# Head section reworked: modulation units in plain group order, zero-padded rows for the two broadcasts, and filler matmuls to keep the tensor engine busy

A Trainium2 kernel in raw Bass, reviewed for correctness before it was run.

## The reference

~~~python
import math
import jax, jax.numpy as jnp
from jax import lax
import numpy as np
D_MODEL = 1024
BATCH = 1
SEQ = 256
DEPTH = 2
N_MIXERS = 2
N_EVEN = (DEPTH + 1) // 2
N_ODD = DEPTH // 2
N_MOD = 6
POOL_WINDOWS = (2, 4, 8, 16)
N_POOL_GROUPS = len(POOL_WINDOWS)
POOL_GROUP_DIM = D_MODEL // N_POOL_GROUPS
N_HEADS = 8
HEAD_DIM = D_MODEL // (2 * N_HEADS)
V_HEAD_DIM = 2 * HEAD_DIM
LAMBDA_VEC_INIT_STD = 0.1
N_BUCKETS = 32
MAX_DISTANCE = 128
Q_BLOCK = 128
D_FF = ((8 * D_MODEL // 3 + 255) // 256) * 256
N_EXPERTS = 8
TOP_K = 2
D_FF_EXPERT = 7 * D_MODEL // 2
EPS = 1e-6
kernel_name = "hybrid_pool_diffattn_moe_trunk"
def rms_norm(x, g):
    xf = x.astype(jnp.float32)
    y = xf * lax.rsqrt(jnp.mean(xf * xf, axis=-1, keepdims=True) + EPS)
    return (y * g.astype(jnp.float32)).astype(x.dtype)
def pool_mixer(h, w_grp, scale):
    B, S, D = h.shape
    hf = h.reshape(B, S, N_POOL_GROUPS, POOL_GROUP_DIM).astype(jnp.float32)
    cs = jnp.cumsum(hf, axis=1)
    count = jnp.arange(1, S + 1, dtype=jnp.float32)
    outs = []
    for g, w in enumerate(POOL_WINDOWS):
        csg = cs[:, :, g]
        lag = jnp.pad(csg, ((0, 0), (w, 0), (0, 0)))[:, :S]
        mean = (csg - lag) / jnp.minimum(count, float(w))[None, :, None]
        outs.append(mean - hf[:, :, g])
    pooled = jnp.stack(outs, axis=2).astype(h.dtype)
    mixed = jnp.einsum('bsgc,gce->bsge', pooled, w_grp)
    return mixed.reshape(B, S, D) * scale
def rel_bucket(q_pos, k_pos):
    n = jnp.maximum(q_pos[:, None] - k_pos[None, :], 0)
    max_exact = N_BUCKETS // 2
    nf = jnp.maximum(n, 1).astype(jnp.float32)
    large = max_exact + (jnp.log(nf / max_exact) / math.log(MAX_DISTANCE / max_exact)
                         * (N_BUCKETS - max_exact)).astype(jnp.int32)
    large = jnp.minimum(large, N_BUCKETS - 1)
    return jnp.where(n < max_exact, n, large)
def diff_attention(h, w_qkv, w_o, subln_g, lam_vecs, rel_bias, lambda_init):
    B, S, D = h.shape
    q, k, v = jnp.split(h @ w_qkv, 3, axis=-1)
    q = q.reshape(B, S, N_HEADS, 2, HEAD_DIM) * (HEAD_DIM ** -0.5)
    k = k.reshape(B, S, N_HEADS, 2, HEAD_DIM)
    v = v.reshape(B, S, N_HEADS, V_HEAD_DIM)
    lv = lam_vecs.astype(jnp.float32)
    lam = jnp.exp(jnp.sum(lv[0] * lv[1])) - jnp.exp(jnp.sum(lv[2] * lv[3])) + lambda_init
    n_blk = S // Q_BLOCK
    q_blocks = q.reshape(B, n_blk, Q_BLOCK, N_HEADS, 2, HEAD_DIM).transpose(1, 0, 2, 3, 4, 5)
    k_pos = jnp.arange(S)
    def attend(args):
        q_blk, blk = args
        q_pos = blk * Q_BLOCK + jnp.arange(Q_BLOCK)
        bias = rel_bias[rel_bucket(q_pos, k_pos)].astype(jnp.float32).transpose(2, 0, 1)
        s = jnp.einsum('bqhcd,bkhcd->bhcqk', q_blk, k).astype(jnp.float32) + bias[None, :, None]
        s = jnp.where(k_pos[None, :] <= q_pos[:, None], s, -jnp.inf)
        p = jax.nn.softmax(s, axis=-1)
        a = p[:, :, 0] - lam * p[:, :, 1]
        return jnp.einsum('bhqk,bkhe->bqhe', a.astype(v.dtype), v)
    o = lax.map(attend, (q_blocks, jnp.arange(n_blk)))
    o = o.transpose(1, 0, 2, 3, 4).reshape(B, S, N_HEADS, V_HEAD_DIM)
    o = rms_norm(o, subln_g) * (1.0 - lambda_init)
    return o.reshape(B, S, D) @ w_o
def swiglu(t, w_gu, w_down):
    g, u = jnp.split(t @ w_gu, 2, axis=-1)
    return (jax.nn.silu(g) * u) @ w_down
def moe_swiglu(h, w_router, w_gu, w_down):
    B, S, D = h.shape
    t = h.reshape(-1, D)
    logits = (t @ w_router).astype(jnp.float32)
    top_val, top_idx = lax.top_k(logits, TOP_K)
    top_w = jax.nn.softmax(top_val, axis=-1)
    gates = jnp.sum(jax.nn.one_hot(top_idx, N_EXPERTS, dtype=jnp.float32) * top_w[..., None], axis=1)
    out = jnp.zeros_like(t)
    for e in range(N_EXPERTS):
        out = out + gates[:, e:e + 1].astype(t.dtype) * swiglu(t, w_gu[e], w_down[e])
    return out.reshape(B, S, D)
def setup_inputs(seed: int = 0) -> dict:
    key = jax.random.key(seed)
    ks = jax.random.split(key, 17)
    f32 = jnp.float32
    D = D_MODEL
    nrm = lambda k, shape, fan_in: jax.random.normal(k, shape, f32) * (fan_in ** -0.5)
    return {
        "x": jax.random.normal(ks[0], (BATCH, SEQ, D), f32),
        "c": jax.random.normal(ks[1], (BATCH, D), f32),
        "w_mod": nrm(ks[2], (DEPTH, D, N_MOD * D), D) * 0.5,
        "b_mod": 0.01 * jax.random.normal(ks[3], (DEPTH, N_MOD * D), f32),
        "norm_g": 1.0 + 0.05 * jax.random.normal(ks[4], (DEPTH, 4, D), f32),
        "pool_w": nrm(ks[5], (N_EVEN, N_POOL_GROUPS, POOL_GROUP_DIM, POOL_GROUP_DIM), POOL_GROUP_DIM),
        "pool_scale": 1.0 + 0.1 * jax.random.normal(ks[6], (N_EVEN, D), f32),
        "w_qkv": nrm(ks[7], (N_ODD, D, 3 * D), D),
        "w_o": nrm(ks[8], (N_ODD, D, D), D),
        "subln_g": 1.0 + 0.05 * jax.random.normal(ks[9], (N_ODD, V_HEAD_DIM), f32),
        "lambda_vecs": LAMBDA_VEC_INIT_STD * jax.random.normal(ks[10], (N_ODD, 4, HEAD_DIM), f32),
        "rel_bias": 0.5 * jax.random.normal(ks[11], (N_BUCKETS, N_HEADS), f32),
        "ffn_w_gu": nrm(ks[12], (N_EVEN, D, 2 * D_FF), D),
        "ffn_w_down": nrm(ks[13], (N_EVEN, D_FF, D), D_FF),
        "w_router": nrm(ks[14], (N_ODD, D, N_EXPERTS), D),
        "moe_w_gu": nrm(ks[15], (N_ODD, N_EXPERTS, D, 2 * D_FF_EXPERT), D),
        "moe_w_down": nrm(ks[16], (N_ODD, N_EXPERTS, D_FF_EXPERT, D), D_FF_EXPERT),
    }
def reference(x, c, w_mod, b_mod, norm_g, pool_w, pool_scale, w_qkv, w_o, subln_g,
              lambda_vecs, rel_bias, ffn_w_gu, ffn_w_down, w_router, moe_w_gu, moe_w_down):
    mod_all = jnp.einsum('bd,lde->lbe', jax.nn.silu(c), w_mod) + b_mod[:, None]
    for i in range(DEPTH):
        j = i // 2
        shift1, scale1, gate1, shift2, scale2, gate2 = jnp.split(mod_all[i], N_MOD, axis=-1)
        h = rms_norm(x, norm_g[i, 0]) * (1.0 + scale1[:, None]) + shift1[:, None]
        if i % N_MIXERS == 0:
            y = pool_mixer(h, pool_w[j], pool_scale[j])
        else:
            lambda_init = 0.8 - 0.6 * math.exp(-0.3 * i)
            y = diff_attention(h, w_qkv[j], w_o[j], subln_g[j], lambda_vecs[j], rel_bias, lambda_init)
        x = x + gate1[:, None] * rms_norm(y, norm_g[i, 1])
        h = rms_norm(x, norm_g[i, 2]) * (1.0 + scale2[:, None]) + shift2[:, None]
        if i % 2 == 0:
            y = swiglu(h, ffn_w_gu[j], ffn_w_down[j])
        else:
            y = moe_swiglu(h, w_router[j], moe_w_gu[j], moe_w_down[j])
        x = x + gate2[:, None] * rms_norm(y, norm_g[i, 3])
    return x
_drawn_inputs = setup_inputs
def setup_inputs(seed=0):
    import zlib
    import numpy as np
    out = dict(_drawn_inputs(seed))
    spreads = {}
    factors = {}
    for name, (base, spread) in spreads.items():
        noise = np.random.default_rng([zlib.crc32(name.encode()), seed]).standard_normal(out[name].shape)
        drawn = base * np.exp(spread * noise) if base else spread * noise
        out[name] = __import__('jax').numpy.asarray(drawn.astype(out[name].dtype))
    for name, factor in factors.items():
        out[name] = (out[name] * factor).astype(out[name].dtype)
    return out
~~~

## The kernel before

This version passed the check below.

Parts that the change does not touch are left out, as marked.

~~~python
import math
from contextlib import ExitStack
import numpy as np
import concourse.bass as bass
from concourse import mybir
from concourse.alu_op_type import AluOpType as ALU
ACT = mybir.ActivationFunctionType
AX_X = mybir.AxisListType.X
F32 = mybir.dt.float32
F32R = mybir.dt.float32r
BF16 = mybir.dt.bfloat16
I32 = mybir.dt.int32
U32 = mybir.dt.uint32
P = 128
D = 1024
S = 256
T = S // P
KC = D // P
EPS = 1e-6
N_MOD = 6
WINDOWS = (2, 4, 8, 16)
NH = 8
HD = 64
N_BUCKETS = 32
MAX_DISTANCE = 128
FF = 2816
NE = 8
FE = 3584
LAMBDA_INIT = 0.8 - 0.6 * math.exp(-0.3 * 1)
NEG = -3.0e38
RAW = 6
SPL = 3
UNIT = 2048
FC = 256
NCF = FF // FC
FCE = 1792
NCE = FE // FCE
UNIT_E = FCE
RING = 16
HEAD_ORDER = (1, 0, 4, 3)
HEAD = [(1, 0), (1, 1), (1, 2), (1, 3), (0, 0), (0, 1), (2, 0), (0, 2), (2, 1), (0, 3), (2, 2), (2, 3),
        (4, 0), (4, 1), (4, 2), (4, 3), (3, 0), (3, 1), (3, 2), (3, 3)]
HEAD_BANK = {1: 1, 0: 0, 4: 0, 3: 1}
WIDE = 6
def summed(r):
    return sum(g != 2 for g, _ in HEAD[:r + 1])
FFN_MODS = [[], [(1, 0, 0), (1, 0, 1)], [(1, 0, 2), (1, 0, 3)], [(1, 1, 0), (1, 1, 1)], [(1, 1, 2), (1, 1, 3)],
            [(0, 5, 0), (0, 5, 1)], [(0, 5, 2), (0, 5, 3)], [(1, 2, 0), (1, 2, 1)], [(1, 2, 2), (1, 2, 3), (1, 3, 0)],
            [(1, 3, 1), (1, 3, 2), (1, 3, 3)]]
QKV_MODS = [[], [(1, 4, 0), (1, 4, 1)], [(1, 4, 2), (1, 4, 3)], [(1, 5, 0), (1, 5, 1)], [(1, 5, 2), (1, 5, 3)], []]
QKV_ORDER = (4, 0, 1, 2, 3, 5)
R_FFN, Q_FFN = len(HEAD), 0
# ... lines 53 to 56 left out
HT_PARTS = KC
EDGE = max(WINDOWS)
MIX_ORDER = (1, 0)
BAND = P + EDGE
# ... lines 61 to 66 left out
FFN_STEPS, R_LAST_DOWN, Q_LAST_DOWN, N_QKV_MODS = ffn_steps()
R_QKV, Q_QKV = R_LAST_DOWN + 1, Q_LAST_DOWN + 1
R_GROUP = [R_QKV + 2 * g + sum(len(m) for m in QKV_MODS[:g]) for g in range(6)]
R_WO, Q_WO = R_GROUP[5] + 2, Q_QKV + 12
R_MOE, Q_MOE = R_WO + 4, Q_WO + 4
PRE = 16
STEP = 24
EXPERT_UNITS = STEP * NCE
CAP = 96
ROUNDS = 3
GROUPS = CAP // 32
BLOCKS = FCE // P
PIECES = UNIT_E // 256
QUARTER = FCE // 4
assert EXPERT_UNITS % RING == 0 and CAP % 32 == 0
ROW = [[0, 1, 2, 3, 4, 5], [6, 0, 1, 2, 3, 4]]
ROW_ORDER = [[2, 5], [3, 2, 4, 5]]
ROW_BANK = [[None, None, 2, None, None, 2], [None, None, 0, 2, 6, 6]]
ROW_GAIN = {2: 1, 4: 2, 5: 3}
# ... lines 86 to 88 left out
IN_HALVES = [6, 7, 8, 12, 13, 14, 15]
Y2, X3 = (10, 12), (11, 13)
SCATTER_BANK = ((2, 3, 4, 5), (0, 1, 6, 7))
def row_rank(l, g):
    return sum(len(order) for order in ROW_ORDER[:l]) + ROW_ORDER[l].index(g) + 1
def done_rank(l, g):
    return sum((b % 3 == 0) == (g % 3 == 0)
               for a in range(l + 1) for b in ROW_ORDER[a] if row_rank(a, b) <= row_rank(l, g))
# ... lines 97 to 127 left out
def build_trunk(nc, x, c, w_mod, b_mod, norm_g, pool_w, pool_scale, w_qkv, w_o, subln_g, lambda_vecs,
                rel_bias, ffn_w_gu, ffn_w_down, w_router, moe_w_gu, moe_w_down,
                consts_in, pool_in, onehot_in, out):
    bias_dram = nc.dram_tensor("bias_by_distance", (NH, S + P), F32, kind="Internal").ap()
    bias_rows = nc.dram_tensor("bias_by_query", (P, NH, S + P), F32, kind="Internal").ap()
    h_dram = nc.dram_tensor("expert_input", (S, D), F32, kind="Internal").ap()
    choice_dram = [nc.dram_tensor(f"choice{i}", (P, 2 * T), F32, kind="Internal").ap() for i in range(ROUNDS)]
    acc_dram = [nc.dram_tensor(f"expert_sum{i}", (S + P, D), F32, kind="Internal").ap() for i in range(ROUNDS)]
    with ExitStack() as ctx:
        def sb(name, shape, dt=F32):
            return ctx.enter_context(nc.sbuf_tensor(name, shape, dt))
        def sem(name):
            return ctx.enter_context(nc.semaphore(name))
        def early(name, shape, dt=F32):
            return before_experts.enter_context(nc.sbuf_tensor(name, shape, dt))
        sb("pad0", [P, 32])
        raw = sb("raw", [P, RAW, UNIT])
        with ExitStack() as at_first:
            ring_w = at_first.enter_context(nc.sbuf_tensor("ring_w", [P, 2 * SPL, UNIT], F32))
# ... lines 147 to 150 left out
        with ExitStack() as at_first:
            turned_in = at_first.enter_context(nc.sbuf_tensor("turned_in", [P, D], F32))
            turned_act = at_first.enter_context(nc.sbuf_tensor("turned_act", [P, 2, GROUPS * QUARTER], F32))
        thi = sb("thi", [P, UNIT], F32R)
        tlo = sb("tlo", [P, UNIT], F32R)
        with ExitStack() as at_first:
            act_in = at_first.enter_context(nc.sbuf_tensor("act_in", [P, GROUPS * QUARTER], F32))
# ... lines 158 to 237 left out
        onehot = scr[0:N_BUCKETS, 3584:3840]
        relb = scr[0:N_BUCKETS, 3840:3848]
        bias_row = scr[0:NH, 3848:3848 + S + P]
        lamv = scr[:, 4352:4608].rearrange("p (v d) -> p v d", v=4)
        lamj = scr[:, 4608:4672]
        mcol = scr[0:9 * KC, 4672:4672 + P]
        shift_c = gain[:, 0, 0:KC]
        hv = tmp[:, 0:UNIT]
        hv3 = hv.rearrange("p (k s) -> p k s", k=KC)
        wide_src = tmp[0:1, 0:2 * D]
        qk_t = scr[:, 0:4096].rearrange("p (m s) -> p m s", m=2 * NH)
        vs = scr[:, 4096:6144].rearrange("p (t e) -> p t e", t=T)
        ht32 = scr[:, 0:2048].rearrange("p (k s) -> p k s", k=KC)
        moe_out = scr[:, 2048:4096].rearrange("p (t d) -> p t d", t=T)
        y_rows = scr[:, 4096:4096 + 256 * GROUPS]
        chosen = scr[:, 4864:5376]
        chosen_t = chosen.rearrange("p (s i t) -> p i t s", i=2, t=T)
        choice = scr[:, 5376:6144].rearrange("p (g s) -> p g s", g=GROUPS)
        hg = hs[:, 0, 0:256 * GROUPS]
# ... lines 257 to 261 left out
        ps = ctx.enter_context(nc.psum_tensor("ps", [P, 8, 512], F32))
        def bank(b, n=512):
            return ps[:, b, 0:n]
        VALUE_BANK = (5, 5, 5, 5, 5, 6, 7, 5)
        def head_row(g):
            i = HEAD_ORDER.index(g)
            return rows[:, 3, 256 * i:256 * i + 256]
        def head_slot(r):
            i = r - RAW
            if 0 <= i < WIDE:
# ... lines 272 to 299 left out
        c_loaded = sem("c_loaded")
        consts_loaded = sem("consts_loaded")
        more_consts_loaded = sem("more_consts_loaded")
        pool_loaded = [sem(f"pool_loaded{i}") for i in range(2)]
        small_loaded = sem("small_loaded")
        lam_loaded = sem("lam_loaded")
        pool_placed = sem("pool_placed")
        subln_loaded = sem("subln_loaded")
        wr_loaded = sem("wr_loaded")
        scale_loaded = sem("scale_loaded")
        gain_loaded = [sem(f"gain_loaded{i}") for i in range(2)]
        bmod_loaded = [sem(f"bmod_loaded{i}") for i in range(4)]
        first_gain_loaded = sem("first_gain_loaded")
        wide_ps = sem("wide_ps")
        wide_ready = sem("wide_ready")
        head_copied = sem("head_copied")
        first_hi = sem("first_hi")
        first_lo = sem("first_lo")
        mcol_loaded = sem("mcol_loaded")
        cols_ps = sem("cols_ps")
        cols_ready = sem("cols_ready")
        col_ps = sem("col_ps")
        col_step = sem("col_step")
        col_ready = sem("col_ready")
        m1_ps = sem("m1_ps")
        pooled_done = sem("pooled_done")
        ht_v = sem("ht_v")
        rows_zeroed = sem("rows_zeroed")
        zeros_ready = sem("zeros_ready")
        silu_ready = sem("silu_ready")
        gemv = sem("gemv")
        row_ps = sem("row_ps")
        row_done = sem("row_done")
        shift_done = sem("shift_done")
        gated = sem("gated")
# ... lines 335 to 425 left out
        stored = sem("stored")
        ring_loaded = [raw_loaded[(R_MOE + i) % RAW] for i in range(RAW)] + slot_loaded
        def loads_at(m):
            i = m % RING
            return 16 * (m // RING + 1) + (raw_loads(R_MOE + i) - 32 if i < RAW else 32 * (i < RAW + WIDE))
        block = ctx.enter_context(nc.Block())
        @block.sync
        def _(sp):
            def load(r, rounds, halves):
                if 2 <= r < RAW + WIDE:
                    _, landed, n = head_slot(r - 2)
                    sp.wait_ge(landed, n)
                if RAW + WIDE <= r < R_FFN + RAW:
                    u = r - RAW - WIDE if r < 2 * RAW + WIDE else r - RAW
                    if HEAD[u][0] == 2:
                        sp.wait_ge(gate_done, u + 1 - summed(u))
                    else:
                        sp.wait_ge(head_done, summed(u))
                if r >= R_FFN + RAW:
                    sp.wait_ge(unit_done, finished(r - RAW))
                dst, landed, _ = head_slot(r)
                for view, src in halves(dst):
                    sp.dma_start(view, src).then_inc(landed, 16)
            def mod_unit(l, g, pair):
                def halves(dst):
                    for kk in range(2):
# ... lines 452 to 498 left out
            def experts(ps_no):
                u0 = ps_no * NE * EXPERT_UNITS
                def unit(m, e, later, last, src):
                    i = m % RING
                    if ps_no == 0 and m < RING and not last:
# ... lines 504 to 509 left out
                        elif i == RAW + 1 + 2 * SPL:
                            sp.wait_ge(gated, 2 * T + 2)
                        elif i == RAW + 2 + 2 * SPL:
                            sp.wait_ge(h_ready, 4 * T)
# ... lines 514 to 564 left out
        @block.gpsimd
        def _(pool):
            pool.dma_start(mcol[0:6 * KC, :], b_mod[0, :].rearrange("(r j) -> r j", j=P)).then_inc(mcol_loaded, 16)
            for i in range(3):
                pool.dma_start(mcol[(6 + i) * KC:(7 + i) * KC, :],
                               norm_g[i // 2, 2 * (i % 2), :].rearrange("(r j) -> r j", j=P)).then_inc(mcol_loaded, 16)
            pool.dma_start(consts[:, 0:2, :], consts_in[:, 0:2 * P].rearrange("p (i s) -> p i s", i=2)).then_inc(consts_loaded, 16)
            pool.dma_start(relb, rel_bias).then_inc(small_loaded, 16)
            pool.dma_start(onehot, onehot_in).then_inc(small_loaded, 16)
            pool.dma_start(wide_src[:, 0:D], pool_scale[0:1, :]).then_inc(scale_loaded, 16)
            pool.dma_start(wide_src[:, D:2 * D], norm_g[0, 1:2, :]).then_inc(first_gain_loaded, 16)
            pool.memset(rows[:, 2, :], 0.0).then_inc(rows_zeroed, 1)
            pool.wait_ge(rows_zeroed, 1)
            pool.dma_start(rows[0:1, 2, :], b_mod[0:1, 2 * D:3 * D]).then_inc(bmod_loaded[0], 16)
            pool.memset(bias_row[:, S:S + P], NEG).then_inc(dist_ready, 1)
            pool.memset(minus_half[:, :], -0.5).then_inc(half_ready, 1)
            pool.memset(rows[:, 5, :], 0.0).then_inc(rows_zeroed, 1)
            pool.wait_ge(rows_zeroed, 2)
            pool.dma_start(rows[0:1, 5, :], b_mod[0:1, 5 * D:6 * D]).then_inc(bmod_loaded[1], 16)
            def next_gain(i, before):
                pool.wait_ge(row_done, done_rank(*before))
                pool.dma_start(gain[:, i % 2, :], norm_g[i // 4, i % 4, :].partition_broadcast(P)).then_inc(gain_loaded[i % 2], 16)
            def inverse_roots(i, col):
                for t in range(T):
# ... lines 589 to 598 left out
            inverse_roots(0, 0)
            pool.wait_ge(wide_ready, 1)
            pool.wait_ge(pool_loaded[1], 16)
            for ch in range(2):
# ... lines 603 to 636 left out
            for pair in range(4):
                pool.wait_ge(omse_ready, pair + 1)
                o4 = oss[:, 2 * pair:2 * pair + 2, :].rearrange("p h t -> p (h t)")
                pool.tensor_tensor(o4, o4, minus_half[:, 0:4], ALU.pow).then_inc(orstd_ready, 1)
            pool.wait_ge(o_ps, NH)
            pool.dma_start(gain[:, 0, :], norm_g[1, 2, :].partition_broadcast(P)).then_inc(gain_loaded[0], 16)
            next_gain(7, (1, 2))
            pool.wait_ge(unit_done, finished(R_WO + 3))
# ... lines 645 to 714 left out
        def _(act):
# ... lines 716 to 720 left out
            def square_x(i, t):
                if i == 0:
                    act.wait_ge(x_loaded, 16)
                else:
                    act.wait_ge(x_done, T * (i - 1) + t + 1)
                act.activation(ysb[:, t, :], xs[:, t, :], ACT.Square, scale=D ** -0.5,
                               accum_out=ss[:, 4 * i + t:4 * i + t + 1]).then_inc(ss_ready, 1)
# ... lines 728 to 743 left out
            act.activation(silu_c[:, :], silu_c[:, :], ACT.Silu).then_inc(silu_ready, 1)
            def copy_wide(i, b, dst):
                act.wait_ge(wide_ps, i + 1)
                act.copy(dst.rearrange("p (h d) -> p h d", h=2), ps[:, b:b + 2, :]).then_inc(wide_ready, 1)
            for t in range(T):
                square_x(0, t)
            act.wait_ge(cols_ps, 1)
            act.copy(cols[:, :, :], ps[:, 6, 0:9 * KC].rearrange("p (i k) -> p i k", k=KC)).then_inc(cols_ready, 1)
            act.wait_ge(dist_ps, 1)
            act.activation(bias_row[:, 0:S], ps[0:NH, 5, 0:S], ACT.Copy, scale=HD ** 0.5).then_inc(dist_ready, 1)
            for t in range(T):
                normalize_tile(0, t)
            copy_wide(0, 2, rows[:, 6, :])
            copy_wide(1, 2, gain[:, 1, :])
            head_sum(1)
            act.wait_ge(col_ready, 1)
            for b in range(4):
                act.wait_ge(pooled_ps, b + 1)
                for k in (2 * b, 2 * b + 1):
                    act.activation(pooled_t[:, k, :], ps[:, 4 + b, (k % 2) * S:(k % 2) * S + S], ACT.Copy,
                                   scale=modc[:, 0, k:k + 1]).then_inc(pooled_ready, 1)
            square_mixed(1)
            head_sum(0)
            square_mixed(0)
            square_x(1, 0)
            square_x(1, 1)
            normalize_tile(1, 0)
            normalize_tile(1, 1)
            head_sum(4)
            act.wait_ge(gate_done, 4)
            act.wait_ge(head_done, summed(RAW + WIDE - 1))
            head_sum(3)
            def first_high(k):
# ... lines 777 to 825 left out
            def square_residual(t):
                act.wait_ge(tile_half, 3 * t + 2)
                act.activation(ysb[:, t, 0:512], xs[:, t, 0:512], ACT.Square, scale=D ** -0.5,
                               accum_out=ss_half[:, X2[t] - Y1[0]:X2[t] - Y1[0] + 1])
                act.wait_ge(x_done, T + t + 1)
                act.activation(ysb[:, t, 512:D], xs[:, t, 512:D], ACT.Square, scale=D ** -0.5,
                               accum_out=ss[:, X2[t]:X2[t] + 1]).then_inc(ss_ready, 1)
# ... lines 833 to 881 left out
            def at_copy(h):
                act.wait_ge(at_ps, h + 1)
                if h >= 6:
                    act.wait_ge(o_ps, h - 1)
                act.copy(att_at[h % 2], bank(4, 384)).then_inc(at_ready, 1)
            def o_copy(h):
                act.wait_ge(o_ps, h + 1)
# ... lines 889 to 925 left out
            def square_sum():
                act.wait_ge(x_done, T * 2 + 1)
                act.activation(ysb[:, 0, :], xs[:, 0, :], ACT.Square, scale=D ** -0.5,
                               accum_out=ss[:, X3[0]:X3[0] + 1]).then_inc(ss_ready, 1)
# ... lines 930 to 936 left out
            def square_sum_halves():
                act.wait_ge(tile_half, 3 * T + 2)
                act.activation(ysb[:, 1, 0:512], xs[:, 1, 0:512], ACT.Square, scale=D ** -0.5,
                               accum_out=ss_half[:, X3[1] - Y1[0]:X3[1] - Y1[0] + 1])
                act.wait_ge(x_done, T * 2 + 2)
                act.activation(ysb[:, 1, 512:D], xs[:, 1, 512:D], ACT.Square, scale=D ** -0.5,
                               accum_out=ss[:, X3[1]:X3[1] + 1]).then_inc(ss_ready, 1)
# ... lines 944 to 949 left out
            def turned(t, b):
                act.wait_ge(ht_ps, 4 * 2 + 2 * t + b + 1)
                act.copy(ht32[:, 4 * b:4 * b + 4, t * P:t * P + P],
                         bank(2 * t + b).rearrange("p (k s) -> p k s", k=4)).then_inc(ht32_ready, 1)
            square_projected()
            square_sum()
            square_projected_halves()
            for b in range(2):
                turned(0, b)
            act.wait_ge(row_done, done_rank(1, 4))
            turned_shift()
            parts_copied(0, bank(4, P))
# ... lines 962 to 970 left out
            def experts(ps_no):
                q0, j0, n0 = Q_MOE + ps_no * NE * EXPERT_UNITS, ps_no * NE, ps_no * NE * NCE
                b0 = ps_no * (NE - 1)
                def gathered_left():
                    act.wait_ge(g_ps, 1)
                    act.activation(g_t[:, 0:4, 0:CAP], by_slot(bank(3)), ACT.Copy).then_inc(g_hi, 1)
                def silu(n, used):
                    act.wait_ge(unit_used, used)
# ... lines 979 to 1030 left out
        def _(dve):
# ... lines 1032 to 1042 left out
            def gemv_unit(r, l, g, cols, n, rounds=0, ro=0, no=0):
                dve.wait_ge(raw_loaded[r % RAW], raw_loads(r) + 32 * rounds)
                row = rows[:, ROW[l][g], :]
                if n > 0:
                    dve.wait_ge(unit_done, finished(r - 1) + ro)
                dve.scalar_tensor_tensor(row, raw[:, r % RAW, 0:D], cols(0), row, ALU.mult, ALU.add).then_inc(gemv, 1)
                dve.wait_ge(gemv, n + 1 + no)
                dve.scalar_tensor_tensor(row, raw[:, r % RAW, D:2 * D], cols(1), row, ALU.mult, ALU.add).then_inc(unit_done, 1)
            def gemv_units(r, mods, n):
                for i, (l, g, pair) in enumerate(mods):
                    gemv_unit(r + i, l, g, lambda kk: silu_c[:, 2 * pair + kk:2 * pair + kk + 1], n + i)
            def gate_unit(pair):
                src, landed, n = head_slot(HEAD.index((2, pair)))
                row = rows[:, ROW[0][2], :]
                if pair == 0:
                    dve.wait_ge(bmod_loaded[0], 16)
                else:
                    dve.wait_ge(gate_done, pair)
                dve.wait_ge(landed, n)
                link(dve.scalar_tensor_tensor(row, src[:, 0:D], silu_c[:, 2 * pair:2 * pair + 1], row, ALU.mult, ALU.add))
                dve.scalar_tensor_tensor(row, src[:, D:2 * D], silu_c[:, 2 * pair + 1:2 * pair + 2], row,
                                         ALU.mult, ALU.add).then_inc(gate_done, 1)
            def finish_rows(l, groups):
                for g in groups:
# ... lines 1067 to 1074 left out
                    else:
                        dve.wait_ge(wide_ready, 2)
                    if g % 3 == 1:
                        dve.scalar_tensor_tensor(row, src, 1.0, gv, ALU.add, ALU.mult).then_inc(row_done, 1)
                    else:
                        dve.tensor_tensor(row, src, gv, ALU.mult).then_inc(row_done, 1)
            def inverse_root(i, col):
                cc = 4 * i + col
                dve.wait_ge(rstd_ready, cc + 1)
                return rstd[:, cc:cc + 1]
            def residual_mixer():
                gv = rows[:, ROW[0][2], :].rearrange("p (h d) -> p h d", h=2)
                dve.wait_ge(row_done, done_rank(0, 2))
                for t in range(T):
                    dve.wait_ge(ss_ready, 3 + MIX_ORDER.index(t))
                    dve.tensor_tensor(rows[:, t, :].rearrange("p (h d) -> p h d", h=2), ps[:, 4 + 2 * t:6 + 2 * t, :], gv,
                                      ALU.mult).then_inc(gated, 1)
                    rs = inverse_root(0, 2 + MIX_ORDER.index(t))
                    dve.wait_ge(gated, t + 1)
                    dve.scalar_tensor_tensor(xs[:, t, :], rows[:, t, :], rs, xs[:, t, :], ALU.mult, ALU.add).then_inc(x_done, 1)
            def gated_tile(l, g, t, y_col):
                gv = rows[:, ROW[l][g], :].rearrange("p (h d) -> p h d", h=2)
                dve.wait_ge(ss_ready, y_col + 1)
                dve.tensor_tensor(ysb[:, t, :].rearrange("p (h d) -> p h d", h=2), ps[:, 4 + 2 * t:6 + 2 * t, :], gv,
                                  ALU.mult).then_inc(gated, 1)
            def residual_tile(t, base, y_col):
                dve.wait_ge(rstd_ready, y_col + 1)
                dve.wait_ge(gated, base + t + 1)
                dve.scalar_tensor_tensor(xs[:, t, :], ysb[:, t, :], rstd[:, y_col:y_col + 1], xs[:, t, :],
                                         ALU.mult, ALU.add).then_inc(x_done, 1)
            def scale_columns(i, n, src):
                dve.wait_ge(col_ps, n)
                dve.scalar_tensor_tensor(modc[:, 4, :], src, 1.0, cols[:, 3 * i + 1, :], ALU.add, ALU.add).then_inc(col_step, 1)
                dve.wait_ge(col_step, i + 1)
                return dve.tensor_tensor(modc[:, 2 * i, :], modc[:, 4, :], cols[:, 6 + i, :], ALU.mult)
            dve.memset(zeros[:, :], 0.0).then_inc(zeros_ready, 1)
            dve.wait_ge(pool_loaded[0], 16)
            dve.tensor_copy(pool_m[:, :, 0:EDGE], pool_band[:, :, BAND:BAND + EDGE]).then_inc(pool_placed, 1)
            dve.tensor_copy(pool_m[:, :, EDGE:P], pool_band[:, :, EDGE:P]).then_inc(pool_placed, 1)
            dve.wait_ge(cols_ready, 1)
            scale_columns(0, 1, head_columns(1)).then_inc(col_ready, 1)
            dve.wait_ge(silu_ready, 1)
            gate_unit(0)
            gate_unit(1)
            dve.wait_ge(col_ps, 2)
            dve.tensor_tensor(modc[:, 1, :], head_columns(0), cols[:, 0, :], ALU.add).then_inc(col_ready, 1)
            dve.wait_ge(col_ready, 2)
            dve.wait_ge(m1_ps, 1)
            for k in range(KC):
                dve.wait_ge(pooled_ready, k + 1)
                g = k // 2
                dve.scalar_tensor_tensor(pooled_t[:, k, 0:EDGE], ps[:, 1, g * EDGE:g * EDGE + EDGE], modc[:, 1, k:k + 1],
                                         pooled_t[:, k, 0:EDGE], ALU.mult, ALU.add).then_inc(pooled_done, 1)
            gate_unit(2)
            gate_unit(3)
            finish_rows(0, (2,))
            residual_mixer()
            scale_columns(1, 3, head_columns(4)).then_inc(col_ready, 1)
            dve.wait_ge(col_ready, 3)
            for k in range(KC):
                dve.wait_ge(ht_ps, k // 2 + 1)
                dve.tensor_scalar(hv[:, k * S:k * S + S], ps[:, 4 + k // 2, (k % 2) * S:(k % 2) * S + S], modc[:, 2, k:k + 1], None,
                                  ALU.mult).then_inc(ht_v, 1)
            dve.wait_ge(col_ps, 4)
# ... lines 1139 to 1197 left out
            def gated_halves(t):
# ... lines 1199 to 1201 left out
                dve.wait_ge(ss_ready, Y1[t] + 1)
                dve.tensor_tensor(ysb[:, t, 512:D], ps[:, 5 + 2 * t, :], gv[:, 512:D], ALU.mult).then_inc(gated, 1)
            def residual_halves(t):
                rs = rstd[:, Y1[t]:Y1[t] + 1]
                dve.wait_ge(rstd_ready, Y1[t] + 1)
                dve.wait_ge(tile_half, 3 * t + 1)
                dve.scalar_tensor_tensor(xs[:, t, 0:512], ysb[:, t, 0:512], rs, xs[:, t, 0:512], ALU.mult, ALU.add).then_inc(tile_half, 1)
                dve.wait_ge(gated, T + t + 1)
                dve.scalar_tensor_tensor(xs[:, t, 512:D], ysb[:, t, 512:D], rs, xs[:, t, 512:D], ALU.mult, ALU.add).then_inc(x_done, 1)
            def normalize_tile(t):
                rs = rstd[:, X2[t]:X2[t] + 1]
                dve.wait_ge(rstd_ready, X2[t] + 1)
                dve.wait_ge(tile_half, 3 * t + 2)
                dve.tensor_scalar(hs[:, t, 0:512], xs[:, t, 0:512], rs, None, ALU.mult).then_inc(tile_half, 1)
                dve.wait_ge(x_done, T + t + 1)
                dve.tensor_scalar(hs[:, t, 512:D], xs[:, t, 512:D], rs, None, ALU.mult).then_inc(h_ready, 1)
            dve.wait_ge(row_done, done_rank(0, 5))
            gated_halves(0)
            residual_halves(0)
# ... lines 1221 to 1239 left out
            low_pair(0, 0)
            dve.wait_ge(x_done, T + 2)
            dve.tensor_tensor_reduce(ysb[:, 1, :], xs[:, 1, :], xs[:, 1, :], 1.0 / D, 0.0, ALU.mult, ALU.add,
                                     ss[:, X2[1]:X2[1] + 1]).then_inc(ss_ready, 1)
# ... lines 1244 to 1298 left out
            def head_square(h):
# ... lines 1300 to 1302 left out
                for t in range(T):
                    o = hs[:, t, h * P:h * P + P]
                    dve.tensor_tensor_reduce(junk[:, t, :], o, o, 1.0 / P, 0.0, ALU.mult, ALU.add,
                                             oss[:, h, t:t + 1]).then_inc(oms_ready, 1)
            def head_eps(pair):
                dve.wait_ge(oms_ready, 2 * T * (pair + 1))
                o4 = oss[:, 2 * pair:2 * pair + 2, :].rearrange("p h t -> p (h t)")
                dve.tensor_scalar(o4, o4, EPS, None, ALU.add).then_inc(omse_ready, 1)
            def head_norm(pair):
                dve.wait_ge(orstd_ready, pair + 1)
                for h in (2 * pair, 2 * pair + 1):
                    for t in range(T):
# ... lines 1315 to 1379 left out
            dve.wait_ge(gated, 2 * T + 2)
            dve.scalar_tensor_tensor(xs[:, 1, right], ysb[:, 1, right], rs, xs[:, 1, right], ALU.mult, ALU.add).then_inc(x_done, 1)
            dve.wait_ge(tile_half, 3 * T + 2)
            dve.tensor_tensor(hs[:, 1, left], xs[:, 1, left], sv[:, left], ALU.mult).then_inc(tile_half, 1)
            dve.wait_ge(x_done, 2 * T + 2)
            dve.tensor_tensor(hs[:, 1, right], xs[:, 1, right], sv[:, right], ALU.mult).then_inc(scaled, 1)
            dve.wait_ge(lg_ps, 1)
# ... lines 1387 to 1421 left out
            def experts(ps_no):
# ... lines 1423 to 1449 left out
                def gathered_right():
                    dve.wait_ge(g_ps, 2)
                    dve.tensor_copy(g_t[:, 4:8, 0:CAP], by_slot(bank(4))).then_inc(g_lo, 1)
                def turn_gathered(j):
                    dve.wait_ge(gathered, 16 * GROUPS * j)
# ... lines 1455 to 1497 left out
                else:
# ... lines 1499 to 1502 left out
                    token_gates()
                    dve.wait_ge(row_done, done_rank(1, 5))
                dve.tensor_copy(last_slots[:, 0, :], posm[:, :, NE - 1]).then_inc(choice_ready, 1)
                dve.tensor_copy(last_slots[:, 1, :], gates[:, :, NE - 1]).then_inc(choice_ready, 1)
# ... lines 1507 to 1543 left out
            gv = rows[:, ROW[1][5], :]
            dve.wait_ge(row_done, done_rank(1, 5))
            for t in range(T):
                for half in range(2):
                    y = scattered_ps(t, half)
                    dve.wait_ge((y_half, ss_ready)[half], (T + 2, 15)[half] + t)
                    dve.tensor_tensor(y, y, by_quarter(gv[:, half * 512:half * 512 + 512]), ALU.mult).then_inc(gated, 1)
                rs = inverse_root(3, 2 + t)
                for half in range(2):
                    dve.wait_ge(gated, T * 3 + 2 * t + half + 1)
                    x = by_quarter(xs[:, t, half * 512:half * 512 + 512])
                    dve.scalar_tensor_tensor(x, scattered_ps(t, half), rs, x, ALU.mult, ALU.add).then_inc(out_ready, 1)
        @block.tensor
        def _(pe):
# ... lines 1558 to 1574 left out
            def zero_bank(b):
                for h in range(4):
                    pe.matmul(ps[:, b, h * P:h * P + P], zeros[:, :], zeros[:, :], start=(h == 0), stop=False,
                              skip_group_check=True)
            def keep_clock(b, n):
                for i in range(n):
                    pe.matmul(bank(b, P), zeros[:, :], zeros[:, :], start=True, stop=True)
            def head_units(units):
                for r in units:
                    g, pair = HEAD[r]
                    src, landed, n = head_slot(r)
                    pe.wait_ge(landed, n)
                    for kk in range(2):
                        k = 2 * pair + kk
# ... lines 1589 to 1592 left out
                    mm.then_inc(head_done, 1)
            def turn_columns(g):
                pe.wait_ge(head_copied, HEAD_ORDER.index(g) + 1)
                for i in range(2):
                    mm = pe.matmul(head_columns(g)[:, i:KC:2], head_row(g)[:, i * P:i * P + P], ident[:, 0:P:32],
                                   start=True, stop=True, skip_group_check=True)
                mm.then_inc(col_ps, 1)
            def spread(i, b):
                for h in range(2):
                    mm = pe.matmul(bank(b + h), ones[0:1, :], wide_src[:, i * D + h * 512:i * D + h * 512 + 512], start=True, stop=True)
                mm.then_inc(wide_ps, 1)
            def pooled(b):
                for t in range(T):
                    for k in (2 * b, 2 * b + 1):
                        c0 = (k % 2) * S
                        g = k // 2
                        if t == 0:
                            mm = pe.matmul(ps[:, 4 + b, c0:c0 + BAND], hs[:, 0, k * P:k * P + P], pool_band[:, g, 0:BAND],
                                           start=(k % 2 == 0), stop=False, skip_group_check=True)
# ... lines 1612 to 1614 left out
                mm.then_inc(pooled_ps, 1)
            def mix(t):
                for g in range(4):
                    for k in range(2):
                        mm = pe.matmul(ps[:, 4 + 2 * t + g // 2, (g % 2) * FC:(g % 2) * FC + FC],
                                       pooled_t[:, 2 * g + k, t * P:t * P + P], poolw[:, g, k, :],
                                       start=(g % 2 == 0 and k == 0), stop=(k == 1), skip_group_check=True)
                mm.then_inc(mix_ps, 1)
            pe.wait_ge(zeros_ready, 1)
            pe.wait_ge(silu_ready, 1)
            head_units((0,))
            pe.wait_ge(consts_loaded, 16)
            pe.wait_ge(mcol_loaded, 64)
            pe.transpose(ps[:, 6, 0:9 * KC], mcol, ident[0:9 * KC, 0:9 * KC]).then_inc(cols_ps, 1)
            pe.wait_ge(small_loaded, 32)
            pe.matmul(ps[0:NH, 5, 0:S], relb, onehot, start=True, stop=True).then_inc(dist_ps, 1)
            pe.wait_ge(scale_loaded, 16)
            spread(0, 2)
            head_units((1,))
            pe.wait_ge(pool_placed, 2)
            pe.wait_ge(h_ready, T)
            pe.wait_ge(cols_ready, 1)
            pe.wait_ge(dist_ready, 2)
            for b in range(4):
                pooled(b)
            head_units((2,))
            pe.wait_ge(wide_ready, 1)
            pe.wait_ge(first_gain_loaded, 16)
            spread(1, 2)
            head_units((3,))
            turn_columns(1)
            pe.wait_ge(wide_ready, 2)
            pe.wait_ge(col_ready, 1)
            for g in range(4):
                mm = pe.matmul(ps[:, 1, g * EDGE:g * EDGE + EDGE], ones, pool_band[:, g, 0:EDGE], start=(g == 0), stop=True,
                               skip_group_check=True)
            mm.then_inc(m1_ps, 1)
            head_units((4,))
            pe.wait_ge(pooled_ready, KC)
            pe.wait_ge(scale_folded, 2)
            mix(MIX_ORDER[0])
            head_units((5,))
            head_units((7,))
            head_units((9,))
            turn_columns(0)
            pe.wait_ge(pooled_done, KC)
            mix(MIX_ORDER[1])
            pe.wait_ge(gate_done, 4)
            row_sum(0, 2)
            def turn(t):
                pe.wait_ge(h_ready, T + t + 1)
                for b in range(4):
                    for k in (2 * b, 2 * b + 1):
                        c0 = (k % 2) * S + t * P
                        mm = pe.transpose(ps[:, 4 + b, c0:c0 + P], hs[:, t, k * P:k * P + P], ident)
                    if t:
                        mm.then_inc(ht_ps, 1)
            pe.wait_ge(col_ready, 2)
            head_units((12,))
            head_units((13,))
            head_units((14,))
            pe.wait_ge(gated, T)
            head_units((15,))
            turn_columns(4)
            turn(0)
            head_units((16,))
            turn(1)
            head_units((17,))
            head_units((18,))
            head_units((19,))
            turn_columns(3)
            keep_clock(3, 24)
            def ffn_gate_up(s, r, q, first=False):
                for kh in range(2):
                    if not first:
                        pe.wait_ge(unit_done, finished(r + kh))
                    sl = (q + kh) % SPL
                    for kk in range(4):
                        k = 4 * kh + kk
# ... lines 1694 to 1717 left out
            ffn_gate_up(0, R_FFN, 0, first=True)
            pe.wait_ge(x_done, T)
            for b in range(4, 8):
                zero_bank(b)
# ... lines 1722 to 1749 left out
            down_tile(1, ahi, alo, (q + 2) % SPL, False).then_inc(unit_used, 1)
            pe.wait_ge(row_done, done_rank(0, 5))
            half_sums(0)
            down_tile(1, last_hi, last_lo, Q_LAST_DOWN % SPL, True).then_inc(unit_used, 1)
# ... lines 1754 to 1868 left out
            for t in range(T):
                if t:
                    pe.wait_ge(row_done, done_rank(1, 4))
                for u in range(4):
                    half, kh = u % 2, u // 2
# ... lines 1874 to 2078 left out
def kernel(x, c, w_mod, b_mod, norm_g, pool_w, pool_scale, w_qkv, w_o, subln_g, lambda_vecs, rel_bias,
# ... lines 2080 to 2090 left out
    aps = {name: nc.dram_tensor(name, a.shape, F32, kind="ExternalInput").ap() for name, a in arrays.items()}
    out = nc.dram_tensor("out", (1, S, D), F32, kind="ExternalOutput").ap()
# ... lines 2093 to 2096 left out
~~~

## The change

The change speeds up the opening of the kernel, up to the first FFN. Modulation units are streamed group by group (1, 0, 2, 4, 3), and all four gate units move behind the pooled-edge fix, so the vector engine reaches the critical column work sooner. The pool scale and the first gain are loaded into row 0 of zeroed full-height rows, so broadcasting them is a full 128-row matmul with `ones`, placed after the pooling matmuls. Calls to `keep_clock` fill the tensor engine's waits so that its clock does not drop.

~~~diff
--- before.py
+++ after.py
@@ -37,10 +37,9 @@
 NCE = FE // FCE
 UNIT_E = FCE
 RING = 16
 HEAD_ORDER = (1, 0, 4, 3)
-HEAD = [(1, 0), (1, 1), (1, 2), (1, 3), (0, 0), (0, 1), (2, 0), (0, 2), (2, 1), (0, 3), (2, 2), (2, 3),
-        (4, 0), (4, 1), (4, 2), (4, 3), (3, 0), (3, 1), (3, 2), (3, 3)]
+HEAD = [(g, pair) for g in (1, 0, 2, 4, 3) for pair in range(4)]
 HEAD_BANK = {1: 1, 0: 0, 4: 0, 3: 1}
 WIDE = 6
 def summed(r):
     return sum(g != 2 for g, _ in HEAD[:r + 1])
@@ -243,9 +242,9 @@
         mcol = scr[0:9 * KC, 4672:4672 + P]
         shift_c = gain[:, 0, 0:KC]
         hv = tmp[:, 0:UNIT]
         hv3 = hv.rearrange("p (k s) -> p k s", k=KC)
-        wide_src = tmp[0:1, 0:2 * D]
+        wide_rows = [rows[:, 6, :], gain[:, 1, :]]
         qk_t = scr[:, 0:4096].rearrange("p (m s) -> p m s", m=2 * NH)
         vs = scr[:, 4096:6144].rearrange("p (t e) -> p t e", t=T)
         ht32 = scr[:, 0:2048].rearrange("p (k s) -> p k s", k=KC)
         moe_out = scr[:, 2048:4096].rearrange("p (t d) -> p t d", t=T)
@@ -305,12 +304,11 @@
         lam_loaded = sem("lam_loaded")
         pool_placed = sem("pool_placed")
         subln_loaded = sem("subln_loaded")
         wr_loaded = sem("wr_loaded")
-        scale_loaded = sem("scale_loaded")
+        wide_loaded = sem("wide_loaded")
         gain_loaded = [sem(f"gain_loaded{i}") for i in range(2)]
         bmod_loaded = [sem(f"bmod_loaded{i}") for i in range(4)]
-        first_gain_loaded = sem("first_gain_loaded")
         wide_ps = sem("wide_ps")
         wide_ready = sem("wide_ready")
         head_copied = sem("head_copied")
         first_hi = sem("first_hi")
@@ -321,8 +319,9 @@
         col_ps = sem("col_ps")
         col_step = sem("col_step")
         col_ready = sem("col_ready")
         m1_ps = sem("m1_ps")
+        padded = sem("padded")
         pooled_done = sem("pooled_done")
         ht_v = sem("ht_v")
         rows_zeroed = sem("rows_zeroed")
         zeros_ready = sem("zeros_ready")
@@ -431,10 +430,10 @@
         block = ctx.enter_context(nc.Block())
         @block.sync
         def _(sp):
             def load(r, rounds, halves):
-                if 2 <= r < RAW + WIDE:
-                    _, landed, n = head_slot(r - 2)
+                if 3 <= r < RAW + WIDE:
+                    _, landed, n = head_slot(r - 3)
                     sp.wait_ge(landed, n)
                 if RAW + WIDE <= r < R_FFN + RAW:
                     u = r - RAW - WIDE if r < 2 * RAW + WIDE else r - RAW
                     if HEAD[u][0] == 2:
@@ -570,10 +569,11 @@
                                norm_g[i // 2, 2 * (i % 2), :].rearrange("(r j) -> r j", j=P)).then_inc(mcol_loaded, 16)
             pool.dma_start(consts[:, 0:2, :], consts_in[:, 0:2 * P].rearrange("p (i s) -> p i s", i=2)).then_inc(consts_loaded, 16)
             pool.dma_start(relb, rel_bias).then_inc(small_loaded, 16)
             pool.dma_start(onehot, onehot_in).then_inc(small_loaded, 16)
-            pool.dma_start(wide_src[:, 0:D], pool_scale[0:1, :]).then_inc(scale_loaded, 16)
-            pool.dma_start(wide_src[:, D:2 * D], norm_g[0, 1:2, :]).then_inc(first_gain_loaded, 16)
+            pool.wait_ge(padded, 2)
+            pool.dma_start(wide_rows[0][0:1], pool_scale[0:1, :]).then_inc(wide_loaded, 16)
+            pool.dma_start(wide_rows[1][0:1], norm_g[0, 1:2, :]).then_inc(wide_loaded, 16)
             pool.memset(rows[:, 2, :], 0.0).then_inc(rows_zeroed, 1)
             pool.wait_ge(rows_zeroed, 1)
             pool.dma_start(rows[0:1, 2, :], b_mod[0:1, 2 * D:3 * D]).then_inc(bmod_loaded[0], 16)
             pool.memset(bias_row[:, S:S + P], NEG).then_inc(dist_ready, 1)
@@ -753,16 +753,16 @@
             act.activation(bias_row[:, 0:S], ps[0:NH, 5, 0:S], ACT.Copy, scale=HD ** 0.5).then_inc(dist_ready, 1)
             for t in range(T):
                 normalize_tile(0, t)
             copy_wide(0, 2, rows[:, 6, :])
-            copy_wide(1, 2, gain[:, 1, :])
             head_sum(1)
             act.wait_ge(col_ready, 1)
             for b in range(4):
                 act.wait_ge(pooled_ps, b + 1)
                 for k in (2 * b, 2 * b + 1):
                     act.activation(pooled_t[:, k, :], ps[:, 4 + b, (k % 2) * S:(k % 2) * S + S], ACT.Copy,
                                    scale=modc[:, 0, k:k + 1]).then_inc(pooled_ready, 1)
+            copy_wide(1, 2, gain[:, 1, :])
             square_mixed(1)
             head_sum(0)
             square_mixed(0)
             square_x(1, 0)
@@ -1107,16 +1107,16 @@
                 dve.scalar_tensor_tensor(modc[:, 4, :], src, 1.0, cols[:, 3 * i + 1, :], ALU.add, ALU.add).then_inc(col_step, 1)
                 dve.wait_ge(col_step, i + 1)
                 return dve.tensor_tensor(modc[:, 2 * i, :], modc[:, 4, :], cols[:, 6 + i, :], ALU.mult)
             dve.memset(zeros[:, :], 0.0).then_inc(zeros_ready, 1)
+            for row in wide_rows:
+                dve.memset(row, 0.0).then_inc(padded, 1)
             dve.wait_ge(pool_loaded[0], 16)
             dve.tensor_copy(pool_m[:, :, 0:EDGE], pool_band[:, :, BAND:BAND + EDGE]).then_inc(pool_placed, 1)
             dve.tensor_copy(pool_m[:, :, EDGE:P], pool_band[:, :, EDGE:P]).then_inc(pool_placed, 1)
             dve.wait_ge(cols_ready, 1)
             scale_columns(0, 1, head_columns(1)).then_inc(col_ready, 1)
             dve.wait_ge(silu_ready, 1)
-            gate_unit(0)
-            gate_unit(1)
             dve.wait_ge(col_ps, 2)
             dve.tensor_tensor(modc[:, 1, :], head_columns(0), cols[:, 0, :], ALU.add).then_inc(col_ready, 1)
             dve.wait_ge(col_ready, 2)
             dve.wait_ge(m1_ps, 1)
@@ -1124,10 +1124,10 @@
                 dve.wait_ge(pooled_ready, k + 1)
                 g = k // 2
                 dve.scalar_tensor_tensor(pooled_t[:, k, 0:EDGE], ps[:, 1, g * EDGE:g * EDGE + EDGE], modc[:, 1, k:k + 1],
                                          pooled_t[:, k, 0:EDGE], ALU.mult, ALU.add).then_inc(pooled_done, 1)
-            gate_unit(2)
-            gate_unit(3)
+            for pair in range(4):
+                gate_unit(pair)
             finish_rows(0, (2,))
             residual_mixer()
             scale_columns(1, 3, head_columns(4)).then_inc(col_ready, 1)
             dve.wait_ge(col_ready, 3)
@@ -1598,9 +1598,9 @@
                                    start=True, stop=True, skip_group_check=True)
                 mm.then_inc(col_ps, 1)
             def spread(i, b):
                 for h in range(2):
-                    mm = pe.matmul(bank(b + h), ones[0:1, :], wide_src[:, i * D + h * 512:i * D + h * 512 + 512], start=True, stop=True)
+                    mm = pe.matmul(bank(b + h), ones, wide_rows[i][:, h * 512:h * 512 + 512], start=True, stop=True)
                 mm.then_inc(wide_ps, 1)
             def pooled(b):
                 for t in range(T):
                     for k in (2 * b, 2 * b + 1):
@@ -1620,46 +1620,49 @@
                                        pooled_t[:, 2 * g + k, t * P:t * P + P], poolw[:, g, k, :],
                                        start=(g % 2 == 0 and k == 0), stop=(k == 1), skip_group_check=True)
                 mm.then_inc(mix_ps, 1)
             pe.wait_ge(zeros_ready, 1)
+            keep_clock(4, 85)
             pe.wait_ge(silu_ready, 1)
             head_units((0,))
             pe.wait_ge(consts_loaded, 16)
             pe.wait_ge(mcol_loaded, 64)
             pe.transpose(ps[:, 6, 0:9 * KC], mcol, ident[0:9 * KC, 0:9 * KC]).then_inc(cols_ps, 1)
             pe.wait_ge(small_loaded, 32)
             pe.matmul(ps[0:NH, 5, 0:S], relb, onehot, start=True, stop=True).then_inc(dist_ps, 1)
-            pe.wait_ge(scale_loaded, 16)
-            spread(0, 2)
             head_units((1,))
+            keep_clock(4, 8)
             pe.wait_ge(pool_placed, 2)
             pe.wait_ge(h_ready, T)
             pe.wait_ge(cols_ready, 1)
             pe.wait_ge(dist_ready, 2)
             for b in range(4):
                 pooled(b)
             head_units((2,))
-            pe.wait_ge(wide_ready, 1)
-            pe.wait_ge(first_gain_loaded, 16)
-            spread(1, 2)
+            pe.wait_ge(wide_loaded, 32)
+            spread(0, 2)
             head_units((3,))
             turn_columns(1)
-            pe.wait_ge(wide_ready, 2)
+            pe.wait_ge(wide_ready, 1)
+            spread(1, 2)
             pe.wait_ge(col_ready, 1)
             for g in range(4):
                 mm = pe.matmul(ps[:, 1, g * EDGE:g * EDGE + EDGE], ones, pool_band[:, g, 0:EDGE], start=(g == 0), stop=True,
                                skip_group_check=True)
             mm.then_inc(m1_ps, 1)
-            head_units((4,))
+            head_units((4, 5))
             pe.wait_ge(pooled_ready, KC)
             pe.wait_ge(scale_folded, 2)
             mix(MIX_ORDER[0])
-            head_units((5,))
-            head_units((7,))
-            head_units((9,))
+            head_units((6, 7))
             turn_columns(0)
+            pe.wait_ge(wide_ready, 2)
+            keep_clock(3, 20)
             pe.wait_ge(pooled_done, KC)
             mix(MIX_ORDER[1])
+            for pair in range(1, 4):
+                pe.wait_ge(gate_done, pair)
+                keep_clock(3, 20)
             pe.wait_ge(gate_done, 4)
             row_sum(0, 2)
             def turn(t):
                 pe.wait_ge(h_ready, T + t + 1)
@@ -1670,18 +1673,27 @@
                     if t:
                         mm.then_inc(ht_ps, 1)
             pe.wait_ge(col_ready, 2)
             head_units((12,))
+            pe.wait_ge(row_done, done_rank(0, 2))
+            keep_clock(3, 12)
+            pe.wait_ge(gated, 1)
             head_units((13,))
+            pe.wait_ge(x_done, 1)
+            keep_clock(3, 12)
+            pe.wait_ge(gated, T)
             head_units((14,))
-            pe.wait_ge(gated, T)
+            keep_clock(3, 16)
+            turn(0)
             head_units((15,))
             turn_columns(4)
-            turn(0)
+            turn(1)
             head_units((16,))
-            turn(1)
+            keep_clock(3, 20)
             head_units((17,))
+            keep_clock(3, 20)
             head_units((18,))
+            keep_clock(3, 20)
             head_units((19,))
             turn_columns(3)
             keep_clock(3, 24)
             def ffn_gate_up(s, r, q, first=False):
~~~

## The check

The check is the build for the chip, then a run in the instruction-level simulator with its race detector on. The run must end, and the outputs must be finite and agree with the reference within bounds. The ways it can end:

A. it passes
B. a data race: two accesses to the same memory (SBUF, PSUM or DRAM) that nothing orders, a PSUM bank conflict among them
C. a semaphore race: a wait that different increments can meet, or an increment or clear that is not ordered with a wait and can change what the wait sees
D. deadlock or hang: instructions wait on each other for ever, whether the build finds the cycle, the simulator stops, or the run times out
E. NaN or inf turns up in an output or on the way
F. wrong values: finite, but they differ from the reference by more than the check allows
G. a read of memory that was never written or still holds another tile's data, or an access out of bounds
H. the build refuses the kernel: no space, an operand or instruction that the hardware rules do not allow, or a check of the builder such as low-precision accumulation
I. the chip stops the program with an error

## The review, before the run

**Padded rows (new data path).** `rows[:, 6, :]` and `gain[:, 1, :]` now have four users in turn.
- DVE zeroes both, and each memset increments `padded`.
- Pool runs `pool.wait_ge(padded, 2)`, then issues two DMAs into partition 0, each adding 16 to `wide_loaded`.
- PE waits `wide_loaded, 32`. Neither DMA's partial count can satisfy that alone.
- ACT overwrites each row only after `wide_ps` reaches 1 or 2, which the last matmul reading that row raises.

All 128 partitions are written before PE reads them, so there is no NaN. Rows 1 to 127 are zero, so `ones` with K=128 gives the same sum as the old K=1 product. `ones` is already used at full height in the `m1_ps` matmuls. `rows` already meets `ident` in `turn_columns`, so the dtypes pair.

Later users are ordered too. Pool reads row 6 after `wide_ready` 1. `finish_rows` reads gain 1 after `wide_ready` 2, and `next_gain` follows `row_done`.

**Head order and counts.** Units 0–3 are group 1, 4–7 group 0, 8–11 the gate, 12–15 group 4 and 16–19 group 3. PE runs 0–7 and then 12–19, so `head_done` rises in the order `summed` assumes.
- Loads r=12..17 wait on u=0..5, which is `head_done` 1..6.
- r=18 waits on u=12, which is `summed(12)` = 9, after unit 12 has left the same raw slot.
- `summed(RAW + WIDE - 1)` is 8 before and after.
- Gate units now sit in wide slots 2–5, and PE reads slots 0–1. ACT still waits `gate_done, 4` and `head_done` 8 before `head_sum(3)` and the code after it.
- The throttle change from r-2 to r-3 only waits on earlier loads.

**PSUM banks.** By the Trainium skill's PSUM page, a starting matmul clears accumulate bits over its whole bank on each 32-partition quadrant it writes, so each filler's bank matters.
- Bank 4: both fillers precede `pooled(0)`, and nobody reads the bank yet.
- Bank 3, first filler: it follows `pe.wait_ge(wide_ready, 2)`, after ACT's last read of banks 2 and 3.
- Bank 3, gate loop: it precedes `row_sum(0, 2)` on the same engine.
- Bank 3, later fillers: they follow `row_done, done_rank(0, 2)` = 1, after DVE read the row sums.
- Open head sums use banks 0 and 1, which no filler touches.
- `spread(1, 2)` follows `wide_ready` 1, so ACT has emptied banks 2 and 3.
- `turn(0)` and `turn(1)` rewrite banks 4–7 after `gated, T`. ACT's squares finish earlier, because DVE's gating waits on `ss_ready`.

**Deadlock.**
- PE reaches `spread(0)` needing only Pool's early DMAs and the first `inverse_roots`. ACT's `copy_wide(0)` does not block those.
- `head_sum(1)` needs units 0–3. `turn_columns(1)` then gives `col_ps` 1 and `col_ready` 1, ACT drains the pooled banks, and `copy_wide(1)` finds `wide_ps` 2 already raised.
- `mix(1)` feeds `square_mixed(1)`, then `head_sum(0)`, `turn_columns(0)`, `col_ps` 2, `pooled_done` and `mix(0)`. No edge points back.
- Gate units need loads 8–11, which do not depend on slot reuse. PE's `gate_done` 1..3, `gated, 1` and `x_done, 1` waits follow DVE program order.
- `turn(0)` now precedes unit 15. ACT's `normalize_tile(1, 0)` and `(1, 1)` come before `head_sum(4)` in program order, so they do not need unit 15.

**Other checks.** The number of semaphores is unchanged: two added, two removed. `mix(1)` reads columns 128–255 of `pooled_t` while DVE edits columns 0–15. The per-group sums and gate accumulation keep their order, so numerics do not move.

**Least trusted.** The early lifetime of `rows[:, 6, :]` and `gain[:, 1, :]` is least certain, since an omitted line could use that memory before the broadcast. Next is omitted Pool code that might tie `inverse_roots(1, 0)` to a later head unit. Nothing shown suggests either.

Chances: A 86%, B 5%, C 1%, D 3%, E 1%, F 1%, G 1%, H 2%, I 0%.

Forecast: A.

## The result

The version passed the check. It also gave the right result on a Trainium2 chip.

## An earlier try

An earlier version of this change deadlocked:

~~~text
DeadlockException: Deadlock detected!
simulate(): machine quiescent with 54 timeline(s) still parked — deadlock:
  core 0 I-102: parked on SemWait { wait: SyncWait { sync_type: semaphore, id: 106, ant_name: Some("head_done"), wait_mode: sem_ge_imm, wait_value: Some(5), wait_reg: None }, receive_overhead_ns: 0 }
  core 0 I-2152: parked on SemWait { wait: SyncWait { sync_type: semaphore, id: 164, ant_name: Some("ss_ready"), wait_mode: sem_ge_imm, wait_value: Some(3), wait_reg: None }, receive_overhead_ns: 35 }
  core 0 I-2154: parked on DeviceAcquire { device: Engine { engine: Pool, component: WAIT_STAGE }, role: OTHER, parts: DeviceParts { mask: 65535, mode: 0 } }
  core 0 I-2156: parked on DeviceAcquire { device: Engine { engine: Pool, component: WAIT_STAGE }, role: OTHER, parts: DeviceParts { mask: 65535, mode: 0 } }
  core 0 I-2158: parked on DeviceAcquire { device: Engine { engine: Pool, component: WAIT_STAGE }, role: OTHER, parts: DeviceParts { mask: 65535, mode: 0 } }
  core 0 I-2160: parked on DeviceAcquire { device: Engine { engine: Pool, component: WAIT_STAGE }, role: OTHER, parts: DeviceParts { mask: 65535, mode: 0 } }
[cut]
~~~

From that version to this one:

~~~diff
--- before.py
+++ after.py
@@ -748,26 +748,26 @@
             for t in range(T):
                 square_x(0, t)
             act.wait_ge(cols_ps, 1)
             act.copy(cols[:, :, :], ps[:, 6, 0:9 * KC].rearrange("p (i k) -> p i k", k=KC)).then_inc(cols_ready, 1)
             act.wait_ge(dist_ps, 1)
             act.activation(bias_row[:, 0:S], ps[0:NH, 5, 0:S], ACT.Copy, scale=HD ** 0.5).then_inc(dist_ready, 1)
             for t in range(T):
                 normalize_tile(0, t)
             copy_wide(0, 2, rows[:, 6, :])
-            copy_wide(1, 2, gain[:, 1, :])
             head_sum(1)
             act.wait_ge(col_ready, 1)
             for b in range(4):
                 act.wait_ge(pooled_ps, b + 1)
                 for k in (2 * b, 2 * b + 1):
                     act.activation(pooled_t[:, k, :], ps[:, 4 + b, (k % 2) * S:(k % 2) * S + S], ACT.Copy,
                                    scale=modc[:, 0, k:k + 1]).then_inc(pooled_ready, 1)
+            copy_wide(1, 2, gain[:, 1, :])
             square_mixed(1)
             head_sum(0)
             square_mixed(0)
             square_x(1, 0)
             square_x(1, 1)
             normalize_tile(1, 0)
             normalize_tile(1, 1)
             head_sum(4)
             act.wait_ge(gate_done, 4)
~~~

## Why

**The order of `copy_wide(1, ...)` on ACT against `spread(1, 2)` on PE.** The earlier try decides this place, because the only edit between it and this version moves that one copy.

- PE order in both versions: `spread(0, 2)`, `head_units((3,))`, `turn_columns(1)`, a wait for `wide_ready` 1, `spread(1, 2)`.
- ACT order in the earlier try: `copy_wide(0, ...)`, `copy_wide(1, ...)`, `head_sum(1)`.
- ACT reaches `copy_wide(1, ...)` and waits for `wide_ps` 2. Only `spread(1, 2)` raises it, and PE issues that after `turn_columns(1)`.
- PE reaches `turn_columns(1)` and waits for `head_copied` 1. By its name and place this comes from `head_sum(1)`, whose body is left out. ACT has that call after the copy.

Each engine therefore waits for something the other issues later. The tool text fits. `head_done` parked at 5 matches load r=16, which waits on unit 4 (`summed(4)` = 5), and PE runs unit 4 only after `spread(1, 2)`. `ss_ready` parked at 3 fits mixer squares that ACT never reached. The list is cut, and no printed line names the PE or ACT wait.

The kernel before had no such loop, because its PE code ran `spread(1, 2)` before unit 3 and `turn_columns(1)`. In this version the copy follows `head_sum(1)` and the pooled drain. Neither needs `wide_ready` 2.

The other limit is at PE's `pe.wait_ge(wide_ready, 2)`, which stands before `mix(MIX_ORDER[1])`. If the copy stood after `square_mixed(0)`, which by its place needs that second mix, a new loop would close (not run).

**The padded rows.** DVE zeroes both rows with no wait in front, so `pool.wait_ge(padded, 2)` cannot hold up Pool's later work for long. The loads write partition 0, PE waits for `wide_loaded` 32, and ACT overwrites a row only after its `wide_ps` count. With rows 1 to 127 at zero, a 128-row product with `ones` equals the old one-row product. A wait for 16 could be met by partial increments of both loads. Without the memset, PE would read rows never written. Both slips are not run.

**Fillers and PSUM.** `keep_clock` starts a new group each time, so its bank must hold no open group, and nothing live in the columns it writes.

- Bank 4 fillers come before `pooled(0)`.
- The first bank 3 filler follows `pe.wait_ge(wide_ready, 2)`, after ACT has read banks 2 and 3.
- The gate-loop fillers come before `row_sum(0, 2)` on the same engine.
- The next ones follow `pe.wait_ge(row_done, done_rank(0, 2))`, which is a wait for 1.

The Trainium skill's page "PSUM — Partial Sum Buffer" says two engines on one bank and quadrant collide even at different columns. Here `turn_columns(0)` just before already waits for `head_copied` 2, which by its place comes from `head_sum(0)`, after that copy in ACT's order; the `wide_ready` 2 wait states the order directly.

**Unit order and slot reuse.** Loads r=12 to 17 wait for `head_done` 1 to 6, and r=18 waits for 9, since `summed(12)` skips four gate units. PE runs 0 to 7 and then 12 to 19, so the counts rise in that order. None of these loads waits on a gate unit, in this version or in the one before.

**`turn` moved earlier.** `turn(0)` follows `pe.wait_ge(gated, T)`, so DVE has finished reading banks 4 to 7. ACT normalises both tiles before `head_sum(4)`, so neither `turn(0)` nor unit 15 waits for the other in a loop.

The evidence does not settle whether the fillers save time, nor whether counts such as 85 are well chosen. Left-out bodies (`head_sum`, `square_mixed`, `row_sum`, `inverse_roots`) are read from their callers.

## On a chip

A simulator pass does not show that the `keep_clock` counts hold the array clock up: the Trainium skill's page "TensorE: Matmul & The Clock Gate" says the activity window runs freely, so the point of warming varies from run to run. The result on a Trainium2 chip was right, but no time and no number of runs is shown.

## The review in hindsight

The forecast was right. The deciding step was "`head_sum(1)` needs units 0–3. `turn_columns(1)` then gives `col_ps` 1 and `col_ready` 1, ACT drains the pooled banks, and `copy_wide(1)` finds `wide_ps` 2 already raised." It walks exactly the place where the earlier try hung, in the order of both engines.

Two statements there are looser than the code. "Already raised" is not guaranteed: `col_ready` 1 shows only that PE has finished `turn_columns(1)`, and `spread(1, 2)` may still be pending. That is harmless, since ACT waits and PE needs nothing further from it to issue `spread(1, 2)`. "Needing only Pool's early DMAs and the first `inverse_roots`" omits `pool_placed`, `cols_ready`, `dist_ready` and `padded`; each of these is also satisfied.

The review placed least trust in the lifetime of the two rows. The earlier try shows that the narrow place was the position of `copy_wide(1)` on ACT, which the review checked correctly but did not list there.

## What to carry to other kernels

When a producer is moved later on one engine, list what that engine now waits for before it, and check that the consumer's engine issues those things before it waits for the product. Here, moving `spread(1, 2)` behind `turn_columns(1)` deadlocked until `copy_wide(1, ...)` moved behind `head_sum(1)`. Find the latest safe position as well as the earliest: a later wait on the consumer's own signal bounds it from the other side. For filler matmuls, name the last reader of the bank and the wait that follows it.
